# Transformer layer: spatial-gated MLP, mLSTM heads and product-key expert lookup

A Trainium2 kernel in Tile, and a series of changes to it. Each change is traced through the code, then its result is given.

For the matmuls on weight pieces the kernel splits each fp32 operand into a rounded part and a remainder and sums three products in PSUM with `mm3`; `weight_piece` loads a weight piece on the sync queue and splits it on the scalar and vector engines. Pools are stacked at both ends of SBUF and opened and closed phase by phase: `front` and `front2` for the gated MLP and the mLSTM, `route` for the top-16 routing, `gp`, `cp` and `vp` for the experts. For token block 0, `fetch` gathers expert rows by index, in `dots` and later in `sums`; for the other 384 tokens all experts are evaluated densely, with activations kept in `Ad` and gate weights in `Wd`. Generators such as `combine`, `product` and `sums` are advanced between weight pieces, so their instructions interleave with the matmuls. Tracked reads and writes, slot releases and the `pace` dependencies order the engines.

## The inputs

The reference program's inputs, by name, type and shape:

~~~text
x: float32 [1, 512, 2048]
norm1_g: float32 [2048]
w_in: float32 [2048, 5128]
gm_vnorm_g: float32 [1024]
w_spatial: float32 [8, 128, 128]
b_spatial: float32 [8, 128]
ml_conv_w: float32 [4, 1024]
ml_conv_b: float32 [1024]
ml_b_i: float32 [4]
ml_b_f: float32 [4]
gm_out_g: float32 [1024]
ml_out_g: float32 [1024]
w_out: float32 [2048, 2048]
norm2_g: float32 [2048]
peer_wq: float32 [2048, 1024]
peer_k1: float32 [8, 128, 64]
peer_k2: float32 [8, 128, 64]
peer_u: float32 [16384, 2048]
peer_v: float32 [16384, 2048]
final_g: float32 [2048]
~~~

## The kernel

This version passes the check below.

~~~python
from contextlib import ExitStack
import concourse.bass as bass
import concourse.tile as tile
from concourse import mybir
from concourse._compat import with_exitstack
from concourse.masks import make_identity
F32 = mybir.dt.float32
F32R = mybir.dt.float32r
I32 = mybir.dt.int32
U32 = mybir.dt.uint32
AF = mybir.ActivationFunctionType
ALU = mybir.AluOpType
AX = mybir.AxisListType
PSUM = bass.MemoryType.PSUM
P = 128
T = 512
NT = T // P
D = 2048
KD = D // P
EPS = 1e-6
GH = 8
MH = 4
MV = 256
NP = 8
KP = KD // NP
TOPK = 16
NEG = -3.0e38
BIG = 1.0e30
KSCALE = float(P) ** -0.5
@with_exitstack
def layer(ctx, tc, a, out, dbg=None):
    nc = tc.nc
    dbg = dbg or {}
    def row_bc(src, n):
        return bass.AP(tensor=src.tensor, offset=src.offset, ap=[[0, P], [1, n]])
    def pool(stack, name, bufs=1, side="left"):
        return stack.enter_context(tc.tile_pool(name=name, bufs=bufs, side=side, reuse_waits="tile"))
    keep = pool(ctx, "keep")
    tiny = pool(ctx, "tiny", 4)
    wstack = ExitStack()
    W = {"pool": pool(wstack, "wpool"), "raw": 4, "part": 2}
    ps = ctx.enter_context(tc.tile_pool(name="ps", bufs=4, space=PSUM))
    def bank(tag, name):
        return ps.tile([P, 512], F32, tag=tag, name=name)
    def rstd(dst, ssq, n):
        m = ssq.shape[-1]
        v = tiny.tile([P, 32], F32, tag="rs_v", name="rs_v")[:, :m]
        r = tiny.tile([P, 32], F32, tag="rs_r", name="rs_r")[:, :m]
        t = tiny.tile([P, 32], F32, tag="rs_t", name="rs_t")[:, :m]
        nc.vector.tensor_scalar(v, ssq, 1.0 / n, EPS, op0=ALU.mult, op1=ALU.add)
        nc.scalar.activation(r, v, AF.Sqrt)
        nc.vector.reciprocal(r, r)
        nc.vector.tensor_tensor(t, r, r, op=ALU.mult)
        nc.vector.tensor_tensor(t, t, v, op=ALU.mult)
        nc.vector.tensor_scalar(t, t, -0.5, 1.5, op0=ALU.mult, op1=ALU.add)
        nc.vector.tensor_tensor(dst, r, t, op=ALU.mult)
    def split(src, hi, lo):
        nc.scalar.activation(hi, src, AF.Copy)
        nc.vector.tensor_tensor(lo, src, hi.bitcast(F32), op=ALU.subtract)
    def weight_piece(src, w=KP * 512):
        raw = W["pool"].tile([P, KP * 512], F32, tag="raw", name="raw", bufs=W["raw"])[:, :w]
        hi = W["pool"].tile([P, KP * 512], F32R, tag="whi", name="whi", bufs=W["part"])[:, :w]
        lo = W["pool"].tile([P, KP * 512], F32R, tag="wlo", name="wlo", bufs=W["part"])[:, :w]
        if len(src.shape) == 3:
            j = src.shape[1]
            raw, hi, lo = [z.rearrange("p (j d) -> p j d", j=j) for z in (raw, hi, lo)]
        nc.sync.dma_start(raw, src)
        split(raw, hi, lo)
        return hi, lo
    def mm3(o, sh, sl, mh, ml, start, stop):
        nc.tensor.matmul(o, sh, mh, start=start, stop=False)
        nc.tensor.matmul(o, sh, ml, start=False, stop=False)
        return nc.tensor.matmul(o, sl, mh, start=False, stop=stop)
    ident = keep.tile([P, P], F32, name="ident")
    make_identity(nc, ident)
    th_stack, xs_stack = ExitStack(), ExitStack()
    tp = pool(th_stack, "tp", side="right")
    Th = tp.tile([P, KD, T], F32R, name="Th")
    Tl = tp.tile([P, KD, T], F32R, name="Tl")
    xp = pool(xs_stack, "xp", side="right")
    with ExitStack() as fx:
        fp = pool(fx, "front", side="right")
        f2 = pool(fx, "front2", 2, side="right")
        tri = fp.tile([P, P], F32, name="tri")
        nc.gpsimd.memset(tri, 0.0)
        nc.gpsimd.affine_select(out=tri, in_=tri, pattern=[[1, P]], compare_op=ALU.is_ge,
                                fill=BIG, base=0, channel_multiplier=-1)
        g1 = fp.tile([P, KD], F32, name="g1")
        nc.sync.dma_start(g1, a["g1"])
        small = {}
        for n in ("gm_b", "conv_w", "conv_b", "b_if", "g_out", "wsT"):
            small[n] = fp.tile(list(a[n].shape), F32, name=n)
        nc.gpsimd.dma_start(small["b_if"], a["b_if"])
        pg = bank("sm", "pg")
        for j in range(8):
            if j % 4 == 0:
                hi, lo = weight_piece(a["w_gate"][j // 4])
            xr = W["pool"].tile([P, 2, T], F32, tag="raw", name="raw", bufs=W["raw"])
            nc.sync.dma_start(xr, a["xT"][:, 2 * j:2 * j + 2, :])
            for q in range(2):
                k = 2 * j + q
                nc.scalar.activation(Th[:, k, :], xr[:, q, :], AF.Copy, scale=g1[:, k:k + 1])
                nc.vector.scalar_tensor_tensor(Tl[:, k, :], xr[:, q, :], g1[:, k:k + 1], Th[:, k, :].bitcast(F32),
                                               op0=ALU.mult, op1=ALU.subtract)
                c = slice((k % 8) * P, (k % 8 + 1) * P)
                mm3(pg, hi[:, c], lo[:, c], Th[:, k, :], Tl[:, k, :], k == 0, k == KD - 1)
        sq1 = fp.tile([P, NT], F32, name="sq1")
        for t2 in range(2):
            xn = fp.tile([P, 2, D], F32, tag="hm", name="xn")
            for t in range(2):
                nc.sync.dma_start(xn[:, t, :], a["x"][(2 * t2 + t) * P:(2 * t2 + t + 1) * P, :])
                nc.scalar.activation(xn[:, t, :], xn[:, t, :], AF.Square,
                                     accum_out=sq1[:, 2 * t2 + t:2 * t2 + t + 1])
        for n in ("gm_b", "conv_w", "conv_b", "g_out", "wsT"):
            nc.gpsimd.dma_start(small[n], a[n])
        gv = fp.tile([P, 1024], F32, name="gv")
        nc.gpsimd.dma_start(gv, row_bc(a["gm_v"], 1024))
        wsT = small["wsT"]
        nc.gpsimd.affine_select(out=wsT, in_=wsT, pattern=[[0, GH], [1, P]], compare_op=ALU.is_ge,
                                fill=0.0, base=0, channel_multiplier=-1)
        r1 = fp.tile([P, NT], F32, name="r1")
        rstd(r1, sq1, D)
        pr = bank("sm", "pr")
        for t in range(NT):
            nc.tensor.matmul(pr[:, t * P:(t + 1) * P], r1[:, t:t + 1].to_broadcast([P, P]), ident,
                             start=True, stop=True)
        rbc = fp.tile([P, T], F32, name="rbc")
        nc.vector.tensor_copy(rbc, pr)
        b_if = small["b_if"]
        rows = fp.tile([4, 8, T], F32, tag="vg", name="rows")
        ig, xf, e, u, ln, t1, b, msk = [rows[:, n, :] for n in range(8)]
        M = fp.tile([4, T], F32, name="M")
        ai = fp.tile([4, T], F32, name="ai")
        nc.vector.tensor_tensor(ig, pg[0:4, :], rbc[0:4, :], op=ALU.mult)
        nc.vector.tensor_scalar(ig, ig, b_if[:, 0:1], None, op0=ALU.add)
        nc.vector.tensor_tensor(xf, pg[32:36, :], rbc[32:36, :], op=ALU.mult)
        nc.vector.tensor_scalar(xf, xf, b_if[:, 1:2], None, op0=ALU.add)
        nc.scalar.activation(e, xf, AF.Abs)
        nc.scalar.activation(e, e, AF.Exp, scale=-1.0)
        nc.vector.tensor_scalar(u, e, 1.0, None, op0=ALU.add)
        nc.scalar.activation(ln, u, AF.Ln)
        nc.vector.tensor_scalar(t1, u, 1.0, None, op0=ALU.subtract)
        nc.vector.tensor_tensor(t1, e, t1, op=ALU.subtract)
        nc.vector.reciprocal(u, u)
        nc.vector.tensor_tensor(t1, t1, u, op=ALU.mult)
        nc.vector.tensor_tensor(ln, ln, t1, op=ALU.add)
        nc.vector.tensor_scalar(xf, xf, -1.0, 0.0, op0=ALU.mult, op1=ALU.max)
        lf = xf
        nc.vector.tensor_tensor(lf, xf, ln, op=ALU.add)
        nc.vector.tensor_scalar(lf, lf, -1.0, None, op0=ALU.mult)
        nc.vector.memset(msk, 1.0)
        for c in range(NT):
            nc.vector.memset(msk[:, c * P:c * P + 1], 0.0)
        nc.vector.tensor_tensor_scan(b, msk, lf, initial=0.0, op0=ALU.mult, op1=ALU.add)
        aa = ig
        nc.vector.tensor_tensor(aa, ig, b, op=ALU.subtract)
        mp = fp.tile([4, NT + 1], F32, name="mp")
        nc.vector.memset(mp[:, 0:1], 0.0)
        for c in range(NT):
            s = slice(c * P, (c + 1) * P)
            nc.vector.tensor_tensor_scan(M[:, s], aa[:, s], aa[:, s], initial=mp[:, c:c + 1],
                                         op0=ALU.max, op1=ALU.max)
            l = (c + 1) * P - 1
            nc.vector.tensor_tensor(mp[:, c + 1:c + 2], b[:, l:l + 1], M[:, l:l + 1], op=ALU.add)
            nc.scalar.activation(ai[:, s], M[:, s], AF.Exp, scale=-1.0, bias=mp[:, c:c + 1])
        mt = b
        nc.vector.tensor_tensor(mt, b, M, op=ALU.add)
        pc = bank("sm", "pc")
        for c in range(NT):
            for n, src in enumerate((aa, mt)):
                o = (2 * c + n) * 4
                nc.tensor.matmul(pc[:, o:o + 4], src[:, c * P:(c + 1) * P], ident[0:4, 0:4],
                                 start=True, stop=True)
        cols = fp.tile([P, NT, 2, 4], F32, name="cols")
        nc.vector.tensor_copy(cols.rearrange("p a b c -> p (a b c)"), pc[:, 0:32])
        floor = fp.tile([P, NT, 4], F32, name="floor")
        nc.scalar.activation(floor, cols[:, :, 1, :], AF.Exp, scale=-1.0)
        qk = xp.tile([P, 8, T], F32, tag="sA", name="qk")
        for ch in range(2):
            pq = [bank("mm", f"pq{ch}_{i}") for i in range(4)]
            for j in range(NP):
                hi, lo = weight_piece(a["w_in"][ch, j])
                for i in range(4):
                    for q in range(KP):
                        k = KP * j + q
                        c = slice(q * 512 + i * P, q * 512 + (i + 1) * P)
                        mm3(pq[i], hi[:, c], lo[:, c], Th[:, k, :], Tl[:, k, :], k == 0, k == KD - 1)
            for i in range(4):
                ct = 4 * ch + i
                pre = f2.tile([P, 3 + T], F32, tag="pre", name="pre")
                nc.vector.memset(pre[:, 0:3], 0.0)
                nc.vector.tensor_tensor(pre[:, 3:], pq[i], rbc, op=ALU.mult)
                cv = f2.tile([P, T], F32, tag="cv", name="cv")
                w = small["conv_w"]
                nc.vector.tensor_scalar(cv, pre[:, 0:T], w[:, ct, 0:1], None, op0=ALU.mult)
                for j in range(1, 4):
                    nc.vector.scalar_tensor_tensor(cv, pre[:, j:j + T], w[:, ct, j:j + 1], cv,
                                                   op0=ALU.mult, op1=ALU.add)
                nc.scalar.activation(qk[:, ct, :], cv, AF.Silu, bias=small["conv_b"][:, ct:ct + 1])
                if ch == 1:
                    nc.vector.tensor_scalar(qk[:, ct, :], qk[:, ct, :], KSCALE, None, op0=ALU.mult)
        def project(ch, evac):
            pn = [bank("mm", f"pn{ch}_{t}") for t in range(NT)]
            for j in range(NP):
                hi, lo = weight_piece(a["w_in"][ch, j])
                for t in range(NT):
                    for q in range(KP):
                        k = KP * j + q
                        c = slice(q * 512, (q + 1) * 512)
                        s = slice(t * P, (t + 1) * P)
                        mm3(pn[t], Th[:, k, s], Tl[:, k, s], hi[:, c], lo[:, c], k == 0, k == KD - 1)
            for t in range(NT):
                evac(t, pn[t])
        mv = xp.tile([P, NT, MH, MV + 1], F32, tag="sB", name="mv")
        for t in range(NT):
            nc.vector.memset(mv[:, t, :, MV:MV + 1], 1.0)
        for hf in range(2):
            def ev(t, p, hf=hf):
                nc.vector.tensor_scalar(mv[:, t, 2 * hf:2 * hf + 2, 0:MV], p.rearrange("p (h v) -> p h v", h=2),
                                        r1[:, t:t + 1], None, op0=ALU.mult)
            project(2 + hf, ev)
        hm = fp.tile([P, NT, 1024], F32, tag="hm", name="hm")
        Cs = fp.tile([P, MH, MV + 1], F32, name="Cs")
        for c in range(NT):
            s = slice(c * P, (c + 1) * P)
            l = P - 1
            mb = bank("sm", f"mb{c}")
            ab = bank("sm", f"ab{c}")
            for h in range(MH):
                sel = ident[0:4, h:h + 1].to_broadcast([4, P])
                nc.tensor.matmul(mb[:, h * P:(h + 1) * P], sel, M[:, s], start=True, stop=True)
                nc.tensor.matmul(ab[:, h * P:(h + 1) * P], sel, ai[:, s], start=True, stop=True)
            mbv = mb.rearrange("p (h t) -> p h t", h=MH)
            abv = ab.rearrange("p (h t) -> p h t", h=MH)
            E = f2.tile([P, MH, P], F32, tag="E", name="E")
            for h in range(MH):
                nc.vector.scalar_tensor_tensor(E[:, h, :], mbv[:, h, :], cols[:, c, 0, h:h + 1], tri,
                                               op0=ALU.subtract, op1=ALU.max)
            nc.scalar.activation(E, E, AF.Exp, scale=-1.0)
            if c > 0:
                qa = f2.tile([P, MH, P], F32, tag="qa", name="qa")
                nc.vector.tensor_tensor(qa, qk[:, 0:4, s], abv, op=ALU.mult)
                ac = f2.tile([P, MH], F32, tag="ac", name="ac")
                nc.vector.tensor_copy(ac, abv[:, :, l])
            pS = bank("sm", f"pS{c}")
            for h in range(MH):
                nc.tensor.matmul(pS[:, h * P:(h + 1) * P], qk[:, 4 + h, s], qk[:, h, s], start=True, stop=True)
            sT = f2.tile([P, MH, P], F32, tag="sT", name="sT")
            nc.vector.tensor_tensor(sT, pS.rearrange("p (h t) -> p h t", h=MH), E, op=ALU.mult)
            if c < NT - 1:
                pk = bank("sm", f"pk{c}")
                for h in range(MH):
                    nc.tensor.transpose(pk[:, h * P:(h + 1) * P], qk[:, 4 + h, s], ident)
                kw = f2.tile([P, MH, P], F32, tag="kw", name="kw")
                for h in range(MH):
                    nc.vector.tensor_scalar(kw[:, h, :], pk[:, h * P:(h + 1) * P], E[:, h, l:l + 1], None,
                                            op0=ALU.mult)
            for h in range(MH):
                pn = bank("sm", f"pn{c}_{h}")[:, 0:MV + 1]
                nc.tensor.matmul(pn, sT[:, h, :], mv[:, c, h, :], start=True, stop=c == 0)
                if c > 0:
                    nc.tensor.matmul(pn, qa[:, h, :], Cs[:, h, :], start=False, stop=True)
                dn = tiny.tile([P, 2], F32, tag="dn", name="dn")
                nc.vector.tensor_copy(dn[:, 0:1], pn[:, MV:MV + 1])
                nc.vector.scalar_tensor_tensor(dn[:, 1:2], dn[:, 0:1], -1.0, floor[:, c, h:h + 1],
                                               op0=ALU.mult, op1=ALU.max)
                nc.vector.tensor_tensor(dn[:, 0:1], dn[:, 0:1], dn[:, 1:2], op=ALU.max)
                nc.vector.reciprocal(dn[:, 1:2], dn[:, 0:1])
                nc.vector.tensor_scalar(hm[:, c, h * MV:(h + 1) * MV], pn[:, 0:MV], dn[:, 1:2], None, op0=ALU.mult)
                if c < NT - 1:
                    pC = bank("sm", f"pC{c}_{h}")[:, 0:MV + 1]
                    nc.tensor.matmul(pC, kw[:, h, :], mv[:, c, h, :], start=True, stop=True)
                    if c == 0:
                        nc.scalar.activation(Cs[:, h, :], pC, AF.Copy)
                    else:
                        nc.vector.scalar_tensor_tensor(Cs[:, h, :], Cs[:, h, :], ac[:, h:h + 1], pC,
                                                       op0=ALU.mult, op1=ALU.add)
        vg = fp.tile([P, NT, 1024], F32, tag="vg", name="vg")
        sqv = fp.tile([P, NT, 2], F32, name="sqv")
        for hf in range(2):
            def ev(t, p, hf=hf):
                o = vg[:, t, hf * 512:(hf + 1) * 512]
                nc.scalar.activation(o, p, AF.Gelu_apprx_tanh, scale=r1[:, t:t + 1])
                nc.scalar.activation(f2.tile([P, T], F32, tag="cv", name="cv"), o, AF.Square, accum_out=sqv[:, t, hf:hf + 1])
            project(4 + hf, ev)
        sv1 = fp.tile([P, NT], F32, name="sv1")
        nc.vector.tensor_tensor(sv1, sqv[:, :, 0], sqv[:, :, 1], op=ALU.add)
        rv = fp.tile([P, NT], F32, name="rv")
        rstd(rv, sv1, 1024)
        for t in range(NT):
            nc.vector.scalar_tensor_tensor(vg[:, t, :], vg[:, t, :], rv[:, t:t + 1], gv, op0=ALU.mult, op1=ALU.mult)
        for h in range(GH):
            px = bank("sm", f"px{h}")
            d = slice(h * P, (h + 1) * P)
            for t in range(NT):
                nc.tensor.matmul(px[:, t * P:(t + 1) * P], wsT[:, h, :], vg[:, t, d], start=True, stop=True)
            nc.vector.tensor_scalar(vg[:, :, d], px.rearrange("p (t d) -> p t d", t=NT),
                                    small["gm_b"][:, h:h + 1], None, op0=ALU.add)
        def head_norm(y, hf, nh, nm):
            w = 512 // nh
            o = hf * 512
            sq = fp.tile([P, NT, nh], F32, name=f"sq_{nm}{hf}")
            for t in range(NT):
                for h in range(nh):
                    nc.scalar.activation(f2.tile([P, T], F32, tag="cv", name="cv")[:, 0:w],
                                         y[:, t, o + h * w:o + (h + 1) * w], AF.Square, accum_out=sq[:, t, h:h + 1])
            rr = fp.tile([P, NT, nh], F32, name=f"rr_{nm}{hf}")
            rstd(rr.rearrange("p a b -> p (a b)"), sq.rearrange("p a b -> p (a b)"), w)
            for h in range(nh):
                for t in range(NT):
                    v = y[:, t, o + h * w:o + (h + 1) * w]
                    nc.vector.tensor_scalar(v, v, rr[:, t, h:h + 1], None, op0=ALU.mult)
        for hf in range(2):
            def ev(t, p, hf=hf):
                o = vg[:, t, hf * 512:(hf + 1) * 512]
                uu = f2.tile([P, 512], F32, tag="cv", name="cv")
                nc.scalar.activation(uu, p, AF.Gelu_apprx_tanh, scale=r1[:, t:t + 1])
                nc.vector.tensor_tensor(o, o, uu, op=ALU.mult)
            project(6 + hf, ev)
            head_norm(vg, hf, 4, "gm")
        for hf in range(2):
            def ev(t, p, hf=hf):
                o = hm[:, t, hf * 512:(hf + 1) * 512]
                uu = f2.tile([P, 512], F32, tag="cv", name="cv")
                nc.scalar.activation(uu, p, AF.Sigmoid, scale=r1[:, t:t + 1])
                nc.vector.tensor_tensor(o, o, uu, op=ALU.mult)
            project(8 + hf, ev)
            head_norm(hm, hf, 2, "ml")
        for k in range(KD):
            y = (vg, hm)[k // 8]
            d = slice((k % 8) * P, (k % 8 + 1) * P)
            py = bank("sm", f"py{k}")
            for t in range(NT):
                nc.tensor.transpose(py[:, t * P:(t + 1) * P], y[:, t, d], ident)
            go = small["g_out"][:, k:k + 1]
            nc.scalar.activation(Th[:, k, :], py, AF.Copy, scale=go)
            nc.vector.scalar_tensor_tensor(Tl[:, k, :], py, go, Th[:, k, :].bitcast(F32),
                                           op0=ALU.mult, op1=ALU.subtract)
        xa = xp.tile([P, 2, D], F32, tag="sA", name="xa")
        xb = xp.tile([P, 2, D], F32, tag="sB", name="xb")
        xs = [xa[:, 0, :], xa[:, 1, :], xb[:, 0, :], xb[:, 1, :]]
        sq2 = keep.tile([P, NT, 4], F32, name="sq2")
        for t in range(NT):
            nc.gpsimd.dma_start(xs[t], a["x"][t * P:(t + 1) * P, :])
        for ch in range(4):
            po = [bank("mm", f"po{ch}_{t}") for t in range(NT)]
            for j in range(NP):
                hi, lo = weight_piece(a["w_out"][ch, j])
                for t in range(NT):
                    for q in range(KP):
                        k = KP * j + q
                        c = slice(q * 512, (q + 1) * 512)
                        s = slice(t * P, (t + 1) * P)
                        mm3(po[t], Th[:, k, s], Tl[:, k, s], hi[:, c], lo[:, c], k == 0, k == KD - 1)
            for t in range(NT):
                o = xs[t][:, ch * 512:(ch + 1) * 512]
                nc.vector.tensor_tensor(o, po[t], o, op=ALU.add)
                nc.scalar.activation(f2.tile([P, T], F32, tag="cv", name="cv"), o, AF.Square,
                                     accum_out=sq2[:, t, ch:ch + 1])
        if "x2" in dbg:
            for t in range(NT):
                nc.sync.dma_start(dbg["x2"][t * P:(t + 1) * P, :], xs[t])
    eidx = keep.tile([P, P], I32, name="eidx")
    gate0 = keep.tile([P, P], F32, name="gate0")
    x2d = tc.dram_tile([NT, P, D], F32, name="x2d")
    h2d = tc.dram_tile([P, D], F32, name="h2d")
    with ExitStack() as mx:
        mid = pool(mx, "mid", side="right")
        g2c = mid.tile([P, KD], F32, name="g2c")
        nc.gpsimd.dma_start(g2c, a["g2c"])
        ss2 = mid.tile([P, NT], F32, name="ss2")
        r2 = mid.tile([P, NT], F32, name="r2")
        nc.vector.tensor_reduce(ss2, sq2, axis=AX.X, op=ALU.add)
        rstd(r2, ss2, D)
        for t in range(NT):
            dg = mid.tile([P, P], F32, name="dg", bufs=2)
            nc.vector.tensor_scalar(dg, ident, r2[:, t:t + 1], None, op0=ALU.mult)
            for kb in range(4):
                pt = bank("sm", f"pt{t}_{kb}")
                s = slice(t * P, (t + 1) * P)
                for q in range(4):
                    k = 4 * kb + q
                    z = pt[:, q * P:(q + 1) * P]
                    nc.tensor.matmul(z, xs[t][:, k * P:(k + 1) * P], dg, start=True, stop=True)
                    nc.scalar.activation(Th[:, k, s], z, AF.Copy, scale=g2c[:, k:k + 1])
                    nc.vector.scalar_tensor_tensor(Tl[:, k, s], z, g2c[:, k:k + 1], Th[:, k, s].bitcast(F32),
                                                   op0=ALU.mult, op1=ALU.subtract)
        g2 = mid.tile([P, D], F32, name="g2")
        nc.gpsimd.dma_start(g2, row_bc(a["g2"], D))
        hn = mid.tile([P, D], F32, name="hn")
        nc.vector.scalar_tensor_tensor(hn, xs[0], r2[:, 0:1], g2, op0=ALU.mult, op1=ALU.mult)
        nc.gpsimd.dma_start(h2d, hn)
        for t in range(NT):
            nc.gpsimd.dma_start(x2d[t], xs[t])
    xs_stack.close()
    rstack = ExitStack()
    rp = pool(rstack, "route", side="right")
    kk = rp.tile([P, 8, 256], F32, name="kk")
    nc.gpsimd.dma_start(kk, a["kk"])
    io16 = rp.tile([P, 16], F32, name="io16")
    nc.gpsimd.iota(io16, pattern=[[1, 16]], base=0, channel_multiplier=0, allow_small_or_imprecise_dtypes=True)
    qp = rp.tile([P, 8, T], F32, name="qp")
    for ch in range(2):
        pq = [bank("mm", f"pw{ch}_{i}") for i in range(4)]
        for j in range(NP):
            hi, lo = weight_piece(a["wq"][ch, j])
            for i in range(4):
                for q in range(KP):
                    k = KP * j + q
                    c = slice(q * 512 + i * P, q * 512 + (i + 1) * P)
                    mm3(pq[i], hi[:, c], lo[:, c], Th[:, k, :], Tl[:, k, :], k == 0, k == KD - 1)
        for i in range(4):
            nc.scalar.activation(qp[:, 4 * ch + i, :], pq[i], AF.Copy)
    wstack.close()
    W["pool"] = pool(ctx, "wpool2")
    W["raw"], W["part"] = 4, 4
    gstack = ExitStack()
    gp = pool(gstack, "gp")
    h20 = gp.tile([P, D], F32, name="h20")
    nc.gpsimd.dma_start(h20, h2d)
    sels = [gp.tile([P, 3, P], F32, name=f"sels{t}") for t in range(NT)]
    def top16(src, vals, idx):
        nc.vector.max(out=vals[:, 0:8], in_=src)
        nc.vector.max_index(out=idx[:, 0:8], in_max=vals[:, 0:8], in_values=src)
        nc.vector.match_replace(out=src, in_to_replace=vals[:, 0:8], in_values=src, imm_value=NEG)
        nc.vector.max(out=vals[:, 8:16], in_=src)
        nc.vector.max_index(out=idx[:, 8:16], in_max=vals[:, 8:16], in_values=src)
    def route(t):
        s = slice(t * P, (t + 1) * P)
        sc = rp.tile([P, 16, P], F32, name="sc")
        val = rp.tile([P, 16, TOPK], F32, name="val")
        ind = rp.tile([P, 16, TOPK], U32, name="ind")
        sv = rp.tile([P, 8, TOPK], F32, name="sv")
        pos = rp.tile([P, 8, TOPK], U32, name="pos")
        for hb in range(4):
            pz = bank("sm", f"pz{t}_{hb}")
            for q in range(2):
                h = 2 * hb + q
                nc.tensor.matmul(pz[:, q * 256:(q + 1) * 256], qp[:, h, s], kk[:, h, :], start=True, stop=True)
            nc.scalar.activation(sc[:, 4 * hb:4 * hb + 4, :], pz.rearrange("p (l n) -> p l n", l=4), AF.Copy)
            for l in range(4 * hb, 4 * hb + 4):
                top16(sc[:, l, :], val[:, l, :], ind[:, l, :])
                if l % 2:
                    yield
            for h in (2 * hb, 2 * hb + 1):
                cand = rp.tile([P, TOPK, TOPK], F32, name="cand")
                nc.vector.tensor_tensor(cand, val[:, 2 * h, :, None].to_broadcast([P, TOPK, TOPK]),
                                        val[:, 2 * h + 1, None, :].to_broadcast([P, TOPK, TOPK]), op=ALU.add)
                top16(cand.rearrange("p a b -> p (a b)"), sv[:, h, :], pos[:, h, :])
                yield
        inf = rp.tile([P, 16, TOPK], F32, name="inf")
        nc.vector.tensor_copy(inf, ind)
        for n in range(2):
            ru = rp.tile([P, 8, TOPK], U32, name="ru")
            if n == 0:
                nc.vector.tensor_scalar(ru, pos, 4, None, op0=ALU.logical_shift_right)
            else:
                nc.vector.tensor_scalar(ru, pos, 15, None, op0=ALU.bitwise_and)
            rf = rp.tile([P, 8 * TOPK], F32, name="rf")
            nc.vector.tensor_copy(rf, ru.rearrange("p a b -> p (a b)"))
            for h in range(8):
                oh = rp.tile([P, TOPK, TOPK], F32, name="oh")
                r = slice(h * TOPK, (h + 1) * TOPK)
                nc.vector.tensor_tensor(oh, rf[:, r, None].to_broadcast([P, TOPK, TOPK]),
                                        io16[:, None, :].to_broadcast([P, TOPK, TOPK]), op=ALU.is_equal)
                nc.vector.tensor_tensor(oh, oh, inf[:, 2 * h + n, None, :].to_broadcast([P, TOPK, TOPK]),
                                        op=ALU.mult)
                nc.vector.tensor_reduce(sels[t][:, n, r], oh, axis=AX.X, op=ALU.add)
                if h % 2:
                    yield
        g3 = sels[t][:, 2, :].rearrange("p (h k) -> p h k", h=8)
        nc.vector.tensor_tensor(g3, sv, sv[:, :, 0:1].to_broadcast([P, 8, TOPK]), op=ALU.subtract)
        nc.scalar.activation(g3, g3, AF.Exp)
        gs = rp.tile([P, 8], F32, name="gs")
        nc.vector.tensor_reduce(gs, g3, axis=AX.X, op=ALU.add)
        nc.vector.reciprocal(gs, gs)
        nc.vector.tensor_tensor(g3, g3, gs[:, :, None].to_broadcast([P, 8, TOPK]), op=ALU.mult)
        if t == 0:
            ef = rp.tile([P, P], F32, name="ef")
            nc.vector.scalar_tensor_tensor(ef, sels[t][:, 0, :], float(P), sels[t][:, 1, :],
                                           op0=ALU.mult, op1=ALU.add)
            nc.vector.tensor_copy(eidx, ef)
        yield
    NB = (T - P) // 32
    Wd = tc.dram_tile([NB, P, P, 32], F32, name="Wd")
    def combine():
        for t in range(1, NT):
            yield from route(t)
        rstack.close()
        with ExitStack() as wx:
            wp = pool(wx, "wp", side="right")
            io = wp.tile([P, P], F32, name="io")
            nc.gpsimd.iota(io, pattern=[[1, P]], base=0, channel_multiplier=0, allow_small_or_imprecise_dtypes=True)
            for t in range(1, NT):
                pt = bank("sm", f"pst{t}")
                for n in range(3):
                    nc.tensor.transpose(pt[:, n * P:(n + 1) * P], sels[t][:, n, :], ident)
                sT = wp.tile([P, 3, P], F32, name="selT", bufs=2)
                nc.scalar.activation(sT, pt[:, 0:384].rearrange("p (n t) -> p n t", n=3), AF.Copy)
                for blk in range(4):
                    wst = wp.tile([P, P, 32], F32, name="wst", bufs=2)
                    for f in range(8):
                        pw = bank("sm", f"pwb{t}_{blk}_{f}")
                        for i in range(4):
                            c = blk * 32 + f * 4 + i
                            o1 = wp.tile([P, P], F32, name="o1", bufs=4)
                            o2 = wp.tile([P, P], F32, name="o2", bufs=4)
                            nc.vector.tensor_scalar(o1, io, sT[:, 0, c:c + 1], sT[:, 2, c:c + 1],
                                                    op0=ALU.is_equal, op1=ALU.mult)
                            nc.vector.tensor_scalar(o2, io, sT[:, 1, c:c + 1], None, op0=ALU.is_equal)
                            nc.tensor.matmul(pw[:, i * P:(i + 1) * P], o2, o1, start=True, stop=True)
                        nc.scalar.activation(wst[:, :, f * 4:f * 4 + 4].rearrange("p i t -> p t i"),
                                             pw.rearrange("p (t i) -> p t i", t=4), AF.Copy)
                        yield
                    nc.gpsimd.dma_start(Wd[(t - 1) * 4 + blk], wst)
    act = gp.tile([P, P], F32, name="act")
    pace = []
    LAG = 4
    def fetch(src, table, q):
        g = src.tile([P, D], F32, tag="g", name="g", bufs=3)
        i = nc.gpsimd.indirect_dma_start(out=g, out_offset=None, in_=table,
                                         in_offset=bass.IndirectOffsetOnAxis(ap=eidx[:, q:q + 1], axis=0))
        if len(pace) > LAG:
            tc.add_manual_dep(i.ins, pace[-1 - LAG].name, mybir.DependencyInfo(
                mybir.DependencyClass.Sync, mybir.DependencyReason.DATA), reason="pace")
        return g
    def dots():
        for q in range(P):
            g = fetch(gp, a["peer_u"], q)
            nc.vector.tensor_tensor_reduce(out=Th[:, :, 0:P], in0=h20.rearrange("p (k t) -> p k t", k=KD),
                                           in1=g.rearrange("p (k t) -> p k t", k=KD), op0=ALU.mult, op1=ALU.add,
                                           scale=1.0, scalar=0.0, accum_out=act[:, q:q + 1])
            yield
    def advance(g, n):
        for _ in range(n):
            if next(g, 0) == 0:
                return False
        return True
    NE = P
    GE = 8
    NG = NE // GE
    TD = T - P
    Ad = [tc.dram_tile([P, GE, TD], F32, name=f"Ad{g}") for g in range(NG)]
    first, second, comb = route(0), dots(), combine()
    LA = 3
    NPC = 2 * NE
    cpstack = ExitStack()
    C, At, Wt = [], [], []
    def product(g):
        A, c, w = At[g % len(At)], C[g % len(C)], Wt[0]
        for j in range(0, GE, 4):
            nc.sync.dma_start(A[:, j:j + 4], Ad[g][:, j:j + 4])
            yield
        for b in range(0, NB, 4):
            nc.sync.dma_start(w[:, b:b + 4], Wd[b:b + 4, :, g * GE:(g + 1) * GE, :].rearrange("b p i t -> p b i t"))
            yield
        for j in range(0, GE, 2):
            s = slice(j, j + 2)
            av = A[:, s].rearrange("p j (b t) -> p j b t", t=32)
            nc.vector.tensor_tensor(av, av, w[:, :, s].rearrange("p b j t -> p j b t"), op=ALU.mult)
            split(A[:, s], c[:, 0, s], c[:, 1, s])
            yield
    def v_piece(n):
        g, ch, pc = n // (4 * (GE // 2)), n // (GE // 2) % 4, n % (GE // 2)
        r = (g * GE + 2 * pc) * P
        return weight_piece(a["peer_v"][r:r + 2 * P, ch * 512:(ch + 1) * 512].rearrange("(j p) d -> p j d", p=P))
    queue = [weight_piece(a["u"][n]) for n in range(LA)]
    started = 0
    owed = 0.0
    owed_c = 0.0
    begun = None
    for n in range(NPC):
        e, hf = n // 2, n % 2
        if n + LA < NPC:
            queue.append(weight_piece(a["u"][n + LA]))
        else:
            queue.append(v_piece(n + LA - NPC))
        if n % 4 == 0:
            ast = gp.tile([P, 2, TD], F32, name="ast", bufs=2)
        if hf == 0:
            pu = bank("mm", f"pu{e}")[:, 0:TD]
        hi, lo = queue.pop(0)
        for q in range(8):
            k = 8 * hf + q
            c = slice(q * P, (q + 1) * P)
            last = mm3(pu, hi[:, c], lo[:, c], Th[:, k, P:], Tl[:, k, P:], k == 0, k == KD - 1)
        pace.append(last.ins)
        if hf == 1:
            nc.scalar.activation(ast[:, e % 2, :], pu, AF.Gelu_apprx_tanh)
            if e % 2 == 1:
                o = e % GE - 1
                nc.scalar.dma_start(Ad[e // GE][:, o:o + 2, :], ast)
        if not started:
            if not advance(first, 1):
                started = n + 1
        else:
            owed += P / float(NPC - started)
            while owed >= 1:
                owed -= 1
                advance(second, 1)
            owed_c += 212.0 / (NPC - 16 - started)
            while owed_c >= 1:
                owed_c -= 1
                if not advance(comb, 1) and begun is None:
                    cp = pool(cpstack, "cp", side="right")
                    At.append(cp.tile([P, GE, TD], F32, name="At0"))
                    Wt.append(cp.tile([P, NB, GE, 32], F32, name="Wt0"))
                    C.append(cp.tile([P, 2, GE, TD], F32R, name="C0"))
                    begun = product(0)
            if begun is not None:
                advance(begun, 1)
    assert begun is not None
    advance(second, P)
    advance(begun, GE + 5)
    nc.scalar.activation(gate0, act, AF.Gelu_apprx_tanh)
    nc.vector.tensor_tensor(gate0, gate0, sels[0][:, 2, :], op=ALU.mult)
    gstack.close()
    vp = pool(ctx, "vp")
    At.append(vp.tile([P, GE, TD], F32, name="At1"))
    C.append(tp.tile([P, 2, GE, TD], F32R, tag="Tl", name="C1"))
    acc = tp.tile([P, NT, D], F32, tag="Th", name="acc")
    def sums():
        nc.sync.dma_start(acc[:, 0, :], x2d[0])
        for q in range(P):
            g = fetch(vp, a["peer_v"], q)
            nc.vector.scalar_tensor_tensor(acc[:, 0, :], g, gate0[:, q:q + 1], acc[:, 0, :],
                                           op0=ALU.mult, op1=ALU.add)
            yield
    sq3 = vp.tile([P, 3, 4], F32, name="sq3")
    ss3 = vp.tile([P, 4], F32, name="ss3")
    r3 = vp.tile([P, 4], F32, name="r3")
    third = sums()
    nv = NG * 4 * (GE // 2)
    n = 0
    for g in range(NG):
        c = C[g % 2]
        nxt = product(g + 1) if g + 1 < NG else iter(())
        for ch in range(4):
            if g == 0:
                nc.sync.dma_start(acc[:, 1:NT, ch * 512:(ch + 1) * 512],
                                  x2d[1:NT, :, ch * 512:(ch + 1) * 512].rearrange("t p d -> p t d"))
            po = [bank(("mm", "sm")[ch % 2], f"pv{g}_{ch}_{t}") for t in range(3)]
            def part(pc, t, hi, lo):
                s = slice(t * P, (t + 1) * P)
                for j in range(2):
                    e = 2 * pc + j
                    r = mm3(po[t], c[:, 0, e, s], c[:, 1, e, s], hi[:, j], lo[:, j], e == 0, e == GE - 1)
                return r
            def close(t):
                o = acc[:, t + 1, ch * 512:(ch + 1) * 512]
                nc.vector.tensor_tensor(o, po[t], o, op=ALU.add)
                if g == NG - 1:
                    nc.scalar.activation(vp.tile([P, 512], F32, name="sj"), o, AF.Square,
                                         accum_out=sq3[:, t, ch:ch + 1])
                    nc.vector.tensor_tensor(o, o, fg[:, ch * 512:(ch + 1) * 512], op=ALU.mult)
            if g == NG - 1 and ch == 3:
                while n + len(queue) < nv:
                    queue.append(v_piece(n + len(queue)))
                held = [queue.pop(0) for _ in range(GE // 2)]
                for t in range(3):
                    for pc in range(GE // 2):
                        part(pc, t, *held[pc])
                    close(t)
                    nc.vector.tensor_reduce(ss3[:, t:t + 1], sq3[:, t, :], axis=AX.X, op=ALU.add)
                    rstd(r3[:, t:t + 1], ss3[:, t:t + 1], D)
                    for hf in range(2):
                        s = slice(hf * 1024, (hf + 1) * 1024)
                        o = acc[:, t + 1, s]
                        if hf:
                            nc.scalar.activation(o, o, AF.Copy, scale=r3[:, t:t + 1])
                        else:
                            nc.vector.tensor_scalar(o, o, r3[:, t:t + 1], None, op0=ALU.mult)
                        nc.sync.dma_start(out[(t + 1) * P:(t + 2) * P, s], o)
                continue
            for pc in range(GE // 2):
                if n + LA < nv:
                    queue.append(v_piece(n + LA))
                hi, lo = queue.pop(0)
                for t in range(3):
                    last = part(pc, t, hi, lo)
                pace.append(last.ins)
                n += 1
                if n > 16:
                    owed += P / (nv - 36.0)
                    while owed >= 1:
                        owed -= 1
                        advance(third, 1)
                advance(nxt, 1)
            for t in range(3):
                close(t)
        if g == NG - 2:
            advance(third, P)
            fg = vp.tile([P, D], F32, tag="g", name="fg", bufs=3)
            nc.sync.dma_start(fg, row_bc(a["final_g"], D))
            y = vp.tile([P, D], F32, tag="g", name="y", bufs=3)
            nc.scalar.activation(y, acc[:, 0, :], AF.Square, accum_out=ss3[:, 3:4])
            rstd(r3[:, 3:4], ss3[:, 3:4], D)
            nc.vector.scalar_tensor_tensor(y, acc[:, 0, :], r3[:, 3:4], fg, op0=ALU.mult, op1=ALU.mult)
            nc.sync.dma_start(out[0:P, :], y)
    cpstack.close()
    th_stack.close()
def prepare(i):
    import numpy as np
    A = {n: np.asarray(v) for n, v in i.items()}
    x = A["x"][0]
    w = A["w_in"]
    def cols(m, lo, hi):
        n = (hi - lo) // 512
        return m[:, lo:hi].reshape(NP, KP, P, n, 512).transpose(3, 0, 2, 1, 4).reshape(n, NP, P, KP * 512)
    wg = np.zeros((D, P), np.float32)
    wg[:, 0:4] = w[:, 5120:5124]
    wg[:, 32:36] = w[:, 5124:5128]
    kk = np.zeros((P, 8, 256), np.float32)
    kk[0:64, :, 0:128] = A["peer_k1"].transpose(2, 0, 1)
    kk[64:128, :, 128:256] = A["peer_k2"].transpose(2, 0, 1)
    o = {
        "xT": x.T.reshape(KD, P, T).transpose(1, 0, 2),
        "x": x,
        "g1": A["norm1_g"].reshape(KD, P).T,
        "w_gate": wg.reshape(2, 8, P, P).transpose(0, 2, 1, 3).reshape(2, P, 1024),
        "w_in": np.concatenate([cols(w, 2048, 4096), cols(w, 1024, 2048), cols(w, 0, 1024), cols(w, 4096, 5120)]),
        "gm_v": A["gm_vnorm_g"],
        "wsT": A["w_spatial"].transpose(2, 0, 1),
        "gm_b": A["b_spatial"].T,
        "conv_w": A["ml_conv_w"].reshape(4, 8, P).transpose(2, 1, 0),
        "conv_b": A["ml_conv_b"].reshape(8, P).T,
        "b_if": np.stack([A["ml_b_i"], A["ml_b_f"]], 1),
        "g_out": np.concatenate([A["gm_out_g"], A["ml_out_g"]]).reshape(KD, P).T,
        "w_out": cols(A["w_out"], 0, D),
        "g2": A["norm2_g"],
        "g2c": A["norm2_g"].reshape(KD, P).T,
        "wq": cols(A["peer_wq"], 0, 1024),
        "kk": kk,
        "u": A["peer_u"].reshape(P, P, 2, 8, P).transpose(0, 2, 4, 3, 1).reshape(2 * P, P, 1024),
        "peer_u": A["peer_u"],
        "peer_v": A["peer_v"],
        "final_g": A["final_g"],
    }
    return {n: np.ascontiguousarray(v) for n, v in o.items()}
def kernel(**inputs):
    import numpy as np
    import concourse.bacc as bacc
    from concourse.bass_utils import run_bass_kernel_spmd as run
    nc = bacc.Bacc("TRN2", target_bir_lowering=False, num_devices=1)
    arrays, args = {}, {}
    for name, v in prepare(inputs).items():
        arrays[f"in_{name}"] = v
        args[name] = nc.dram_tensor(f"in_{name}", v.shape, mybir.dt.from_np(v.dtype), kind="ExternalInput").ap()
    out = nc.dram_tensor("out_0", (T, D), F32, kind="ExternalOutput").ap()
    with tile.TileContext(nc, schedule_with_timeline_sim=True) as tc:
        layer(tc, args, out)
    r = run(nc, [arrays], core_ids=[0])
    return np.asarray(r.results[0]["out_0"]).reshape(1, T, D)
~~~

## The check

Each version is built for the chip and then run in the instruction-level simulator with its race detector on. The run must end, and the outputs must be finite and agree with the reference within bounds. A version can fail by a data race (a PSUM bank conflict among them), a semaphore race, a deadlock, NaN or inf, wrong values, a read of memory that it has not written, or a refusal by the build. The simulator fills memory that was never written with NaN and refuses most reads of bytes that still belong to an earlier tile. Tile gives a tile its slot at its first write; tiles of one tag take their slots in the order in which the code first writes them, while other ready work may be reordered; a deadlock over slots is found when the kernel is built.

## Change 1, to the kernel above

~~~diff
--- before.py
+++ after.py
@@ -548,12 +548,9 @@
     C, At, Wt = [], [], []
     def product(g):
         A, c, w = At[g % len(At)], C[g % len(C)], Wt[0]
-        for j in range(0, GE, 4):
-            nc.sync.dma_start(A[:, j:j + 4], Ad[g][:, j:j + 4])
-            yield
-        for b in range(0, NB, 4):
-            nc.sync.dma_start(w[:, b:b + 4], Wd[b:b + 4, :, g * GE:(g + 1) * GE, :].rearrange("b p i t -> p b i t"))
-            yield
+        nc.scalar.dma_start(A, Ad[g])
+        for n in range(NB):
+            nc.scalar.dma_start(w[:, n], Wd[n][:, g * GE:(g + 1) * GE, :])
         for j in range(0, GE, 2):
             s = slice(j, j + 2)
             av = A[:, s].rearrange("p j (b t) -> p j b t", t=32)
@@ -611,7 +608,7 @@
                 advance(begun, 1)
     assert begun is not None
     advance(second, P)
-    advance(begun, GE + 5)
+    advance(begun, GE)
     nc.scalar.activation(gate0, act, AF.Gelu_apprx_tanh)
     nc.vector.tensor_tensor(gate0, gate0, sels[0][:, 2, :], op=ALU.mult)
     gstack.close()
@@ -681,7 +678,7 @@
                 pace.append(last.ins)
                 n += 1
                 if n > 16:
-                    owed += P / (nv - 36.0)
+                    owed += P / (nv - 64.0)
                     while owed >= 1:
                         owed -= 1
                         advance(third, 1)
~~~

The change moves the loads in `product` to the scalar queue, unsplit for `A` and per block for `w`, without yields, shortens the final advance of `begun`, and runs `sums` faster. Two things are to be checked: whether the scalar queue's waits for `At` and `Wt[0]` form no cycle with the `split` work behind them, and whether `GE` advances carry `product(0)` through its last `split`.

For `product(g + 1)` with g of at least 1, `A` was last used by `product(g - 1)`: its in-place multiply and its `split`. `product(1)` takes the fresh `At1`, in space that `gp` gave up and last used earlier in the code. `w` is always `Wt[0]`, last read by the four multiplies of `product(g)`. A group makes sixteen `advance(nxt, 1)` calls and a product has four yields, so all these uses stand in the code before the thirteen new scalar loads. `Ad` and `Wd` are written earlier too; `combine` has ended before `begun = product(0)`. The activations behind the loads serve later pieces and this product's own `split`. No load waits for them, so no circle closes.

`product` now yields only in `for j in range(0, GE, 2):`. The first call issues one `A` load, twelve `w` loads and the first `split`; the fourth issues the last `split`. `advance(begun, GE)` alone offers eight calls.

`sums` gains 128/(256 - 64) = 2/3 step per piece after `n` = 16. Its 128 steps need at most 193 pieces, ending by `n` = 209, before `fg` takes a `g` slot at 240.

Verdict: it passes the check.

Result: the version passed the check.

## Change 2, to the kernel above

~~~diff
--- before.py
+++ after.py
@@ -611,7 +611,7 @@
                 advance(begun, 1)
     assert begun is not None
     advance(second, P)
-    advance(begun, GE + 5)
+    advance(begun, GE + 2)
     nc.scalar.activation(gate0, act, AF.Gelu_apprx_tanh)
     nc.vector.tensor_tensor(gate0, gate0, sels[0][:, 2, :], op=ALU.mult)
     gstack.close()
@@ -619,8 +619,9 @@
     At.append(vp.tile([P, GE, TD], F32, name="At1"))
     C.append(tp.tile([P, 2, GE, TD], F32R, tag="Tl", name="C1"))
     acc = tp.tile([P, NT, D], F32, tag="Th", name="acc")
+    for t in range(NT):
+        nc.gpsimd.dma_start(acc[:, t, :], x2d[t])
     def sums():
-        nc.sync.dma_start(acc[:, 0, :], x2d[0])
         for q in range(P):
             g = fetch(vp, a["peer_v"], q)
             nc.vector.scalar_tensor_tensor(acc[:, 0, :], g, gate0[:, q:q + 1], acc[:, 0, :],
@@ -681,7 +682,7 @@
                 pace.append(last.ins)
                 n += 1
                 if n > 16:
-                    owed += P / (nv - 36.0)
+                    owed += P / (nv - 64.0)
                     while owed >= 1:
                         owed -= 1
                         advance(third, 1)
~~~

The change loads all of `acc` from `x2d` on the gpsimd queue before `sums`, keeps the `g == 0` loads, advances `begun` by `GE + 2`, and runs `sums` faster. Two things are to be checked: whether `GE + 2` advances complete `product(0)`, and whether every load into `acc` follows the last use of `Th` and precedes any addition to the same bytes.

`product` yields twice for `A` (j = 0, 4), three times for `w` (b = 0, 4, 8) and four times in `for j in range(0, GE, 2):`, nine in all. Each call runs the work ahead of its yield, so the ninth call issues the last `split`. `advance(begun, GE + 2)` allows up to ten calls, beyond those already made in the `NPC` loop, so `product(0)` is complete.

`acc` has tag `Th` in a pool of one buffer, so its first load waits for every accessor of `Th`. The last are the `mm3(pu, ...)` matmuls and the 128 outputs `Th[:, :, 0:P]` of `dots`, issued before the loads by the loop and `advance(second, P)`. `sums` reads `acc[:, 0, :]` after its load. The `g == 0` load of each `ch` is tracked behind the gpsimd load of the same bytes and repeats the same `x2d` data; the first `close` on those columns stands after it in that `ch`. No addition is overwritten.

`sums` at 2/3 step per piece ends by `n` = 209, inside the 240 pieces before `fg`.

Verdict: it passes the check.

Result: the version passed the check.

## Change 3, to the kernel above

~~~diff
--- before.py
+++ after.py
@@ -73,6 +73,11 @@
         return nc.tensor.matmul(o, sl, mh, start=False, stop=stop)
     ident = keep.tile([P, P], F32, name="ident")
     make_identity(nc, ident)
+    zero = keep.tile([P, P], F32, name="zero")
+    nc.vector.memset(zero, 0.0)
+    tri = keep.tile([P, P], F32, name="tri")
+    nc.gpsimd.affine_select(out=tri, in_=zero, pattern=[[1, P]], compare_op=ALU.is_ge,
+                            fill=BIG, base=0, channel_multiplier=-1)
     th_stack, xs_stack = ExitStack(), ExitStack()
     tp = pool(th_stack, "tp", side="right")
     Th = tp.tile([P, KD, T], F32R, name="Th")
@@ -81,10 +86,6 @@
     with ExitStack() as fx:
         fp = pool(fx, "front", side="right")
         f2 = pool(fx, "front2", 2, side="right")
-        tri = fp.tile([P, P], F32, name="tri")
-        nc.gpsimd.memset(tri, 0.0)
-        nc.gpsimd.affine_select(out=tri, in_=tri, pattern=[[1, P]], compare_op=ALU.is_ge,
-                                fill=BIG, base=0, channel_multiplier=-1)
         g1 = fp.tile([P, KD], F32, name="g1")
         nc.sync.dma_start(g1, a["g1"])
         small = {}
@@ -681,7 +682,7 @@
                 pace.append(last.ins)
                 n += 1
                 if n > 16:
-                    owed += P / (nv - 36.0)
+                    owed += P / (nv - 64.0)
                     while owed >= 1:
                         owed -= 1
                         advance(third, 1)
~~~

The change moves `tri` from `front` to `keep`, builds it from a new `zero` tile also in `keep`, and runs `sums` faster. Two things are to be checked: whether the larger `keep` fits in SBUF beside the pools open at each later phase, including `cp`, and whether `affine_select` from `zero` gives `tri` the same mask before `E` reads it.

`keep` held `ident`, `eidx`, `gate0` at 512 B each and `sq2` at 64 B, 1.5625 KiB; `zero` and `tri` raise it to 2.5625 and stay until the end. Removing `tri` from `front` returns 0.5 KiB, so the early phase totals 207.5 KiB with `front2` and fits. That return is gone once `fx` closes.

`cp` is opened when `combine` ends, while `gp` is still open. Then `tiny` takes 1.625, `wpool2` 12 slots of 4 = 48, `tp` 64, and `gp` 44.5: `h20` 8, `sels` 6, `act` 0.5, `g` 24, `ast` 6. With `keep` that is 160.6875 KiB. `At0`, `Wt0` and `C0` ask for 12 + 12 + 24 more, 208.6875 in all. The Trainium skill's SBUF page leaves about 208 of 224 KiB after the descriptor scratch, so `cp` lacks room.

`affine_select` keeps 0 where column minus partition is not negative and fills `BIG` elsewhere, reading `zero` after its memset; the mask `E` reads is unchanged. The build has no space for `cp`.

Verdict: the build refuses it.

Result: the version was refused by the build.

~~~text
ValueError: Not enough space for pool "cp" with 48 kb per partition, max_allocated=0 in MemoryType.SB. There was 47.15625 kb per partition left
  Pool allocated at kernel.py:37
  line 752, in kernel: layer(tc, args, out)
~~~

## Change 4, to the kernel above

~~~diff
--- before.py
+++ after.py
@@ -413,7 +413,7 @@
             nc.scalar.activation(qp[:, 4 * ch + i, :], pq[i], AF.Copy)
     wstack.close()
     W["pool"] = pool(ctx, "wpool2")
-    W["raw"], W["part"] = 4, 4
+    W["raw"], W["part"] = 3, 4
     gstack = ExitStack()
     gp = pool(gstack, "gp")
     h20 = gp.tile([P, D], F32, name="h20")
@@ -681,7 +681,7 @@
                 pace.append(last.ins)
                 n += 1
                 if n > 16:
-                    owed += P / (nv - 36.0)
+                    owed += P / (nv - 64.0)
                     while owed >= 1:
                         owed -= 1
                         advance(third, 1)
~~~

The change reduces `raw` from four slots to three in `wpool2` and advances `sums` at a higher rate per weight piece. Two things are to be checked: whether the `weight_piece` calls queued ahead by `LA` and taken into `held` can always obtain a `raw` slot, and whether the earlier `fetch` calls still satisfy their `pace` dependencies and the three `g` slots.

`W["raw"], W["part"] = 3, 4` stands after `wstack.close()`, so `wpool` and its `xr` tiles keep four slots. A `raw` tile has two readers, the activation and the subtraction in `split`, both in the same `weight_piece` call. Piece m+3 waits for those of piece m, which wait for the `whi` and `wlo` slots freed by the matmuls of piece m-4. With `LA = 3`, trip n queues piece n+3 after the matmuls of piece n-1, so four pairs suffice. `held` takes pieces 252 to 255: four pairs, with 255 on the `raw` slot of 252, already split. All waits run backwards in the code.

A `fetch` waits for `pace[-1 - LAG]`, a matmul four pieces behind the newest entry, which is appended before `advance(third, 1)`. Row q takes the `g` slot of row q-3, freed by that row's `scalar_tensor_tensor`, also earlier. The rate is 128/192 = 2/3, at most one step per piece. 128 steps need at most 193 pieces from `n` = 17, ending by 209; `fg` and `y` take `g` slots after 240.

Verdict: it passes the check.

Result: the version passed the check.
